# A change to a kernel

A Trainium2 kernel in Tile for eight cores. Each change is traced through the code before it is run; then its result is given, and at the end why.

## The inputs

From the reference program:

~~~python
D_MODEL = 1024
BATCH = 1
SEQ = 512
DEPTH = 1
GRID_W = 64
CTX_LEN = 256
D_A = D_MODEL
HEAD_A = 64
H_A = D_A // HEAD_A
R_W = 64
R_A = 64
R_G = 128
SHIFT_W = 3
GN_EPS = 64e-5
D_B = D_MODEL
CHUNK = 128
G_B = 8
C_B = D_B // G_B
N_EXP = 16
CAP_FACTOR = 2
D_FF = 2 * D_MODEL
N_RWKV = 3 * D_A + 2 * R_W + 2 * R_A + R_G
N_IN = N_RWKV + 2 * D_B + 2 * D_MODEL
ALPHA = (2 * DEPTH) ** 0.25
BETA = (8 * DEPTH) ** -0.25
LN_EPS = 1e-5
kernel_name = "hybrid_rwkv7_gmlp_ecmoe_diffusion_block"
_first_inputs = setup_float32
_narrow_inputs = setup_float32
~~~

The reference program's inputs, by name, type and shape, before any split over the cores:

~~~text
x: bfloat16 [1, 512, 1024]
c: bfloat16 [1, 1024]
ctx: bfloat16 [1, 256, 1024]
c_ctx: bfloat16 [1024]
ada_w: bfloat16 [1, 1024, 6144]
ada_b: bfloat16 [1, 6144]
w_in: bfloat16 [1, 1024, 7552]
shift_conv: bfloat16 [1, 3, 3456]
w0: bfloat16 [1, 2, 1024]
w2: bfloat16 [1, 2, 64, 1024]
a0: bfloat16 [1, 2, 1024]
a2: bfloat16 [1, 2, 64, 1024]
g2: bfloat16 [1, 128, 1024]
k_k: bfloat16 [1, 1024]
k_a: bfloat16 [1, 1024]
r_k: bfloat16 [1, 16, 64]
lnx_g: bfloat16 [1, 1024]
lnx_b: bfloat16 [1, 1024]
sgu_ln_g: bfloat16 [1, 1024]
sgu_ln_b: bfloat16 [1, 1024]
sgu_w: bfloat16 [1, 8, 128, 128]
sgu_b: bfloat16 [1, 8, 128]
w_branch_a: bfloat16 [1, 1024, 1024]
w_branch_b: bfloat16 [1, 1024, 1024]
w_out: bfloat16 [1, 1024, 1024]
ln1_g: bfloat16 [1, 1024]
ln1_b: bfloat16 [1, 1024]
router_w: bfloat16 [1, 1024, 16]
exp_w1: bfloat16 [1, 16, 1024, 2048]
exp_w3: bfloat16 [1, 16, 1024, 2048]
exp_w2: bfloat16 [1, 16, 2048, 1024]
ln2_g: bfloat16 [1, 1024]
ln2_b: bfloat16 [1, 1024]
~~~

## The kernel

This version passes the check below. Parts that the changes do not touch are left out, as marked.

~~~python
import math
import ml_dtypes
import numpy as np
import concourse.bass as bass
import concourse.tile as tile
from concourse import mybir
BF = mybir.dt.bfloat16
F32 = mybir.dt.float32
AF = mybir.ActivationFunctionType
OP = mybir.AluOpType
AX = mybir.AxisListType
ALL8 = ("core_a", "core_b", "hbm")
GROUPS = [list(range(8))]
C0 = math.exp(-0.5)
ALPHA = 2.0 ** 0.25
LN_EPS = 1e-5
GN_EPS = 64e-5
def input_shard_spec():
    last3 = (None, None, ALL8)
    last2 = (None, ALL8)
    return {
        "ada_w": last3,
# ... lines 23 to 40 left out
    }
def _tables():
    p = np.arange(128)[:, None]
    s = p % 64
# ... lines 45 to 61 left out
    hs = np.zeros((128, 64))
# ... lines 63 to 74 left out
def kernel(tc, ins, outs):
    nc = tc.nc
    V, S, G, T = nc.vector, nc.scalar, nc.gpsimd, nc.tensor
# ... lines 78 to 80 left out
    pid = nc.sync.partition_id()
    ins = {k: v[tuple(slice(None) for _ in v.shape)] for k, v in ins.items()}
    with tc.tile_pool(name="pers", bufs=1) as pers, \
         tc.tile_pool(name="ringA", bufs=4) as ringA, \
         tc.tile_pool(name="ps", bufs=8, space=bass.MemoryType.PSUM) as psp:
        def after(a, b):
            tc.add_manual_dep(a.ins, b.ins.name, mybir.DependencyInfo(mybir.DependencyClass.Sync, mybir.DependencyReason.DATA))
        def behind(a, b):
            tc.add_manual_dep(a.ins, b.ins.name, mybir.DependencyInfo(mybir.DependencyClass.NoSync, mybir.DependencyReason.SCHED_ONLY))
        def ps(shape, dt=F32):
            return psp.tile(shape, dt, tag="b", name="psb")
        cb = pers.tile([128, tb.shape[1]], BF, name="cb")
        cf = pers.tile([128, 576], F32, name="cf")
        ident = cb[:, 0:128]
# ... lines 95 to 102 left out
        identf = cf[:, 0:128]
# ... lines 104 to 106 left out
        negh = pers.tile([128, 8], F32, name="negh")
        G.memset(negh[:], -0.5)
        flip = [0]
        def evict(dst, src):
            flip[0] ^= 1
            if flip[0]:
                S.copy(dst, src)
            else:
                V.tensor_copy(dst, src)
        def rsqrt(out, in_, n, p=128):
            G.tensor_tensor(out, in_, negh[0:p, 0:n], OP.pow)
        w1d, w3d, w2d = ins["exp_w1"][0], ins["exp_w3"][0], ins["exp_w2"][0]
# ... lines 119 to 126 left out
        NSLOT = 9
        wtile = []
        wdma = []
        def wload(pool, n):
            for _ in range(n):
                src = wsrc[len(wtile)]
                kn = src.shape[1]
                wt = pool.tile([128, kn, 4096 // kn], BF, tag="w", name="wt")
                wtile.append(wt)
                for j in range(4):
                    ks = slice(kn // 4 * j, kn // 4 * j + kn // 4)
                    di = nc.sync.dma_start(out=wt[:, ks, :], in_=src[:, ks, :])
                    if len(wdma) >= 4:
                        after(di, wdma[-4])
                    wdma.append(di)
        ringB_cm = tc.tile_pool(name="ringB", bufs=4, side="right")
        def tok_T(src3, pool, nm):
            pT = ps([128, 8, 64], BF)
            for r in range(8):
                T.transpose(pT[:, r, :], src3(r), ident[0:64, 0:64])
            sT = pool.tile([128, 8, 64], BF, name=nm)
            V.tensor_copy(sT[:], pT[:])
            return sT
        def wmm(sT, wj):
            pp = ps([128, 512])
            for r in range(8):
                for h in range(2):
                    T.matmul(pp[64 * h:64 * h + 64, :], sT[:, r, :], wbt[2 * wj + r // 4][:, r % 4, 512 * h:512 * h + 512],
                             start=(r == 0), stop=(r == 7), skip_group_check=True)
            return pp
        with tc.tile_pool(name="st", bufs=1) as st:
            crow = st.tile([16, 128], BF, name="crow")
            nc.sync.dma_start(out=crow[0:8, :], in_=ins["c"].rearrange("o (k p) -> (o k) p", p=128))
            nc.sync.dma_start(out=crow[8:16, :], in_=ins["c_ctx"].rearrange("(k p) -> k p", p=128))
            adab = st.tile([2, 768], BF, name="adab")
            nc.sync.dma_start(out=adab[:], in_=ins["ada_b"].broadcast_to([2, 768]))
            G.dma_start(out=cb[:, 0:256], in_=tb_d[:, 0:256])
            mid_cm = tc.tile_pool(name="mid", bufs=1)
            mid = mid_cm.__enter__()
            early_cm = tc.tile_pool(name="early", bufs=1, side="right")
            early = early_cm.__enter__()
            hT = early.tile([128, 8, 768], BF, name="hT")
            win2 = early.tile([128, 8, 512], BF, name="win2")
            xt = early.tile([128, 6, 1024], BF, tag="xt", name="xt")
# ... lines 171 to 173 left out
            ada = early.tile([128, 8, 768], BF, tag="ada", name="ada")
# ... lines 175 to 180 left out
            win = early.tile([128, 8, 768], BF, name="win")
            nc.sync.dma_start(out=win[:, :, 384:768], in_=win_d[:, :, 3072:3456])
            rows = st.tile([32, 128], BF, name="rows")
            G.memset(rows[:], 0.0)
            csil = st.tile([16, 128], F32, name="csil")
            S.activation(csil[:], crow[:], AF.Sigmoid)
            crs = st.tile([16, 128], BF, name="crs")
            V.tensor_tensor(crs[:], csil[:], crow[:], OP.mult)
            stt = st.tile([128, 6, 2, 6], F32, name="stt")
            mv = st.tile([128, 6, 2], F32, name="mv")
            ve = st.tile([128, 6], F32, name="ve")
            rs = st.tile([128, 6], F32, name="rs")
# ... lines 193 to 202 left out
            cs = st.tile([128, 2, 8], BF, name="cs")
# ... lines 204 to 209 left out
            modsb = st.tile([2, 768], BF, name="modsb")
            V.tensor_tensor(modsb[:, 0:512], pm0[:], adab[:, 0:512], OP.add)
            modi = V.tensor_tensor(modsb[:, 512:768], pm1[:], adab[:, 512:768], OP.add)
            modall = early.tile([2, 8, 768], BF, name="modall")
            mb = pers.tile([128, 4, 512], BF, name="mb")
            sel2 = st.tile([2, 64], BF, name="sel2")
            G.memset(sel2[:], 0.0)
            G.memset(sel2[0:1, :], 1.0)
            pts = []
            def htrans(k):
                pt = ps([128, 768], BF)
                for i in (4, 5, 0, 1, 2, 3):
                    T.transpose(pt[:, 128 * i:128 * i + 128], xt[:, i, 128 * k:128 * k + 128], ident)
                pts.append(pt)
            def hevict(k):
                pt = pts[k]
                if k % 2 == 0:
                    S.activation(hT[:, k, 0:512], pt[:, 0:512], AF.Identity, bias=mcol[:, k, 0:1], scale=mcol[:, 8 + k, 0:1])
                    S.activation(hT[:, k, 512:768], pt[:, 512:768], AF.Identity, bias=mcol[:, k, 1:2], scale=mcol[:, 8 + k, 1:2])
                else:
                    V.tensor_scalar(hT[:, k, 0:512], pt[:, 0:512], mcol[:, 8 + k, 0:1], mcol[:, k, 0:1], OP.mult, OP.add)
                    V.tensor_scalar(hT[:, k, 512:768], pt[:, 512:768], mcol[:, 8 + k, 1:2], mcol[:, k, 1:2], OP.mult, OP.add)
            for k in range(4):
                htrans(k)
            with tc.collective(replica_groups=GROUPS, shared_outs=[modall[:]], sems=1) as cc:
                inc = cc.remote_dma_broadcast_einops(modall[:], modsb[:], remote_sem=cc.sems[0], repeat="R p f -> S p R f")
                cc.wait_inc(cc.sems[0], inc, acquire=[modall[:]])
            modf = modall[:].rearrange("p r f -> p (r f)")
            shc = ins["shift_conv"][0]
# ... lines 239 to 252 left out
            w2s = st.tile([128, 128], BF, name="w2s")
            nc.sync.dma_start(out=w2s[:], in_=ins["w2"][0].rearrange("d r c -> (d r) c"))
            a2s = st.tile([128, 128], BF, name="a2s")
# ... lines 256 to 260 left out
            g2s = st.tile([128, 128], BF, name="g2s")
            nc.sync.dma_start(out=g2s[:], in_=ins["g2"][0])
            sguw = st.tile([128, 128], BF, name="sguw")
            nc.sync.dma_start(out=sguw[:], in_=ins["sgu_w"][0, 0])
            bvec = st.tile([128, 4, 128], BF, name="bvec")
# ... lines 266 to 272 left out
            def wbload(n):
                for _ in range(n):
                    src = wbsrc[len(wbt)]
                    wt = ringA.tile([128, 4, 1024], BF, tag="w", name="wb")
                    wbt.append(wt)
                    for j in range(2):
                        nc.sync.dma_start(out=wt[:, 2 * j:2 * j + 2, :], in_=src[:, 2 * j:2 * j + 2, :])
# ... lines 280 to 283 left out
            mcol = st.tile([128, 16, 2], F32, name="mcol")
# ... lines 285 to 290 left out
            zp = early.tile([128, 6, 772], BF, name="zp")
            for c0 in (0, 513, 514, 771):
                G.memset(zp[:, :, c0:c0 + 1], 0.0)
            kS = st.tile([128, 768], BF, name="kS")
            vS = st.tile([128, 768], BF, name="vS")
            rS = st.tile([128, 512], BF, name="rS")
            dwT = early.tile([128, 768], BF, name="dwT")
            daT = early.tile([128, 768], BF, name="daT")
            dgT = st.tile([128, 512], BF, name="dgT")
            XC = ((0, 512), (512, 768))
            sg, aa, lastsig = [], [], []
            def projA(c):
                px = ps([128, 512])
                for k in range(8):
                    T.matmul(px[:], win[:, k, 128 * c:128 * c + 128], hT[:, k, 0:512], start=(k == 0), stop=(k == 7))
                S.copy(zp[:, c, 1:513], px[:])
                if c in (0, 5):
                    return
                pcx = ps([128, 256])
                for k in range(8):
                    T.matmul(pcx[:], win[:, k, 128 * c:128 * c + 128], hT[:, k, 512:768], start=(k == 0), stop=(k == 7))
                V.tensor_copy(zp[:, c, 515:771], pcx[:])
            def projB(c, put):
                for lo, hi in XC if c not in (0, 5) else XC[:1]:
                    sx = ps([128, hi - lo])
                    o = 0 if lo == 0 else 514
                    for j in range(3):
                        T.matmul(sx[:], diag[:, 3 * c + j, :], zp[:, c, o + j:o + j + hi - lo], start=(j == 0), stop=(j == 2))
                    put(lo, hi, sx)
            def decay(d):
                sgt = early.tile([128, 768], F32, name=f"sg{d}")
                at = early.tile([128, 768], BF, name=f"aa{d}")
                for lo, hi in XC:
                    pw = ps([128, hi - lo])
                    T.matmul(pw[:], w2s[64 * d:64 * d + 64, :], dwT[64 * d:64 * d + 64, lo:hi], start=True, stop=True)
                    S.activation(sgt[:, lo:hi], pw[:], AF.Sigmoid, bias=col[:, 18 + d:19 + d])
                    pa = ps([128, hi - lo])
                    T.matmul(pa[:], a2s[64 * d:64 * d + 64, :], daT[64 * d:64 * d + 64, lo:hi], start=True, stop=True)
                    lastsig.append(S.activation(at[:, lo:hi], pa[:], AF.Sigmoid, bias=col[:, 20 + d:21 + d]))
                sg.append(sgt)
                aa.append(at)
            def modrows():
                for j in range(4):
                    pr = ps([128, 512])
                    for h in range(2):
                        T.matmul(pr[64 * h:64 * h + 64, :], sel2[:], modf[:, 2048 + 1024 * j + 512 * h:2560 + 1024 * j + 512 * h], start=True, stop=True)
                    V.tensor_scalar(mb[:, j, :], pr[:], 1.0 if j == 2 else 0.0, None, OP.add)
# ... lines 338 to 341 left out
            col = st.tile([128, 32], F32, name="col")
            V.tensor_copy(col[:], prow[:])
            omka = st.tile([128, 1], F32, name="omka")
            V.tensor_scalar(omka[:], col[:, 23:24], -1.0, 1.0, OP.mult, OP.add)
            diag = early.tile([128, 18, 128], BF, name="diag")
# ... lines 347 to 357 left out
            tF = early.tile([128, 4, 768], F32, tag="ada", name="tF")
            tB = early.tile([128, 8, 768], BF, tag="xt", name="tB")
# ... lines 360 to 380 left out
            xsrc = st.tile([128, 4, 384], BF, name="xsrc")
            uv = st.tile([128, 4, 256], F32, name="uv")
            ef = st.tile([128, 4, 256], BF, name="ef")
            vst = st.tile([128, 4, 6], F32, name="vst")
            vmv = st.tile([128, 4, 2], F32, name="vmv")
# ... lines 386 to 392 left out
            cmask = mid.tile([128, 768], BF, name="cmask")
            G.memset(cmask[:], 1.0)
            G.memset(cmask[:].rearrange("p (n t) -> p n t", t=64)[:, :, 0:1], 0.0)
            rk = mid.tile([128, 512], BF, name="rk")
            PC = mid.tile([128, 2, 12], F32, name="PC")
            KR, BT, KT, Z, Bt, Kt = [], [], [], [], [], []
            ch3 = lambda t: t.rearrange("p (n t) -> p n t", t=64)
            for d in range(2):
# ... lines 401 to 419 left out
                if d == 0:
                    er = mid.tile([128, 512], BF, name="er_")
# ... lines 422 to 424 left out
                kr = mid.tile([128, 2, 768], BF, name=f"kr{d}")
                bt = mid.tile([128, 768], BF, name=f"bt{d}")
                kt = mid.tile([128, 768], BF, name=f"kt{d}")
# ... lines 428 to 432 left out
                V.tensor_tensor(bt[:], tm[:], e2[:], OP.mult)
                V.tensor_scalar(tm2[:], aa[d][:], col[:, 23:24], omka[:], OP.mult, OP.add)
                V.tensor_tensor(tm2[:], tm2[:], kS[:], OP.mult)
                if d == 0:
                    V.scalar_tensor_tensor(rk[:], tm2[:, 0:512], col[:, 24:25], rS[:], OP.mult, OP.mult)
                V.tensor_tensor(kt[:], tm2[:], e2[:], OP.mult)
                KR.append(kr); BT.append(bt); KT.append(kt)
            early_cm.__exit__(None, None, None)
            rw_cm = tc.tile_pool(name="rw", bufs=1, reuse_waits="tile")
            rw = rw_cm.__enter__()
            ringB = ringB_cm.__enter__()
            wload(ringB, 4)
            HP = (slice(0, 64), slice(64, 128))
            AT = [rw.tile([128, 2, 6, 4, 64], BF, name=f"AT{d}") for d in range(2)]
            AA = rw.tile([128, 2, 2, 6, 64], BF, name="AA")
            XT = rw.tile([128, 2, 2, 6, 64], BF, name="XT")
            XX = rw.tile([128, 2, 2, 6, 64], BF, name="XX")
            GTs = [rw.tile([128, 2, 2, 6, 64], BF, name=f"GT{q}") for q in range(4)]
            for q in range(4):
                S.activation(GTs[q][:].rearrange("p a b c e -> p (a b c e)"), cb[:, 0:1536], AF.Copy, scale=0.0)
            bc6 = lambda m: m.unsqueeze(1).to_broadcast([128, 6, 64])
            def warm(t, n):
                if n:
                    T.matmul(t[:, 0:n], ident, cb[:, 256:256 + n], start=True, stop=True, skip_group_check=True)
            def psw_(n=0):
                t = ps([128, 512])
                warm(t[:], n)
                return t
            def couple(d, h, src, a0):
                hp = HP[h]
                pA = psw_(256 if a0 == 0 else 0)
                pv4 = pA[:].rearrange("p (i a t) -> p i a t", i=4, a=2)
                for i in range(4):
                    for c in range(2):
                        tk = slice(128 * i + 64 * c, 128 * i + 64 * c + 64)
                        T.matmul(pv4[HP[c], i, :, :], src[d][hp, tk], KR[d][hp, :, tk], start=True, stop=True, skip_group_check=True)
                dst = AT[d][:, h, 0:4, a0:a0 + 2, :].rearrange("p i a t -> p i (a t)")
                msk = mk[d][:, 64 * a0:64 * a0 + 128].unsqueeze(1).to_broadcast([128, 4, 128])
                pv3 = pv4.rearrange("p i a t -> p i (a t)")
                if a0 == 0:
                    V.tensor_tensor(dst, pv3, msk, OP.mult)
                else:
                    S.copy(dst, pv3)
                    G.tensor_tensor(dst, dst, msk, OP.mult)
                pC = psw_()
                pc3 = pC[:, 0:128].rearrange("p (i t) -> p i t", i=2)
                for ii in range(2):
                    for c in range(2):
                        tk = slice(512 + 128 * ii + 64 * c, 512 + 128 * ii + 64 * c + 64)
                        T.matmul(pc3[HP[c], ii, :], src[d][hp, tk], KR[d][hp, 0, tk], start=True, stop=True, skip_group_check=True)
                V.tensor_tensor(AT[d][:, h, 4:6, a0, :], pc3, msk[:, 0:2, 0:64], OP.mult)
            for d in range(2):
                for h in range(2):
# ... lines 486 to 488 left out
                    for i in range(6):
                        for c in range(2):
                            tk = slice(128 * i + 64 * c, 128 * i + 64 * c + 64)
                            T.matmul(pa3[HP[c], i, :], KR[d][hp, 0, tk], BT[d][hp, tk], start=True, stop=True, skip_group_check=True)
                    V.tensor_tensor(AA[:, d, h, :, :], pa3, bc6(mkT[d]), OP.mult)
                    G.tensor_tensor(XX[:, d, h, :, :], AA[:, d, h, :, :], bc6(pairm), OP.mult)
                for h in range(2):
                    G.tensor_tensor(XX[:, d, h, :, :], XX[:, d, h, :, :], bc6(identd), OP.add)
                for h in range(2):
                    couple(d, h, BT, 0)
                    V.tensor_tensor(XT[:, d, h, :, :], AT[d][:, h, :, 0, :], bc6(identd), OP.add)
            for d in range(2):
                for h in range(2):
                    couple(d, h, KT, 2)
            vtok = mid.tile([128, 6, 128], BF, name="vtok")
            jobs = []
            def tokmajor(src, dst):
                pt = ps([128, 6, 128], BF)
                for i in range(6):
                    T.transpose(pt[:, i, :], src[:, 128 * i:128 * i + 128], ident)
                S.copy(dst, pt[:])
            for d in range(2):
                Z.append(mid.tile([128, 6, 256], BF, name=f"z{d}"))
                Bt.append(mid.tile([128, 6, 128], BF, name=f"btk{d}"))
                Kt.append(mid.tile([128, 6, 128], BF, name=f"ktk{d}"))
            jobs.append((vS[:], vtok[:]))
            for d in range(2):
                jobs.append((KR[d][:, 0, :], Z[d][:, :, 0:128]))
            for d in range(2):
                jobs.append((BT[d][:], Bt[d][:]))
            for d in range(2):
                jobs.append((KT[d][:], Kt[d][:]))
# ... lines 521 to 526 left out
            for lv in range(5):
                GT = GTs[lv % 4]
                bsz = 2 << lv
                nb = 32 // bsz
                def half(ap, w):
                    if len(ap.shape) == 2:
                        return ap.rearrange("p (n w b) -> p n w b", w=2, b=bsz)[:, :, w, :]
                    return ap.rearrange("p i (n w b) -> p i n w b", w=2, b=bsz)[:, :, :, w, :]
# ... lines 535 to 545 left out
                for d in range(2):
                    for h in range(2):
# ... lines 548 to 550 left out
                        for i in range(6):
                            for q in HP:
                                T.matmul(px_[q, i, :], XX[q, d, h, i, :], half(GT[q, d, h, i, :], 1 - d), start=False, stop=True, skip_group_check=True)
                        S.copy(half(XT[:, d, h, :, :], 1 - d), blk(px_[:]))
                        if lv < 4:
                            py_ = ps([128, 6, 32])
                            pe = h == 1
                            if pe:
                                for q in HP:
                                    T.matmul(py_[q], ident[q, q], half(XX[q, d, h, :, :], d), start=True, stop=False, skip_group_check=True)
                            for i in range(6):
                                for q in HP:
                                    T.matmul(py_[q, i, :], GT[q, d, h, i, :], half(XX[q, d, h, i, :], d), start=not pe, stop=True, skip_group_check=True)
                            if pe:
                                S.copy(half(XX[:, d, h, :, :], d), blk(py_[:]))
                            else:
                                V.tensor_tensor(half(XX[:, d, h, :, :], d), half(XX[:, d, h, :, :], d), blk(py_[:]), OP.add)
                if lv == 3:
                    psw = ps([128, 128], BF)
                    T.transpose(psw[:], sguw[:], ident)
                    sguT = st.tile([128, 128], BF, name="sguT")
                    V.tensor_scalar(sguT[:], psw[:], 0.5, None, OP.mult)
                    hsb = st.tile([128, 1], F32, name="hsb")
                    V.tensor_scalar(hsb[:], col[:, 25:26], 0.5, None, OP.mult)
                    pvg = ps([128, 4, 2])
                    T.transpose(pvg[:].rearrange("p a b -> p (a b)"), vsall[:, 0, :], identf[0:8, 0:8])
                    vg = st.tile([128, 4, 2], F32, name="vg")
                    V.tensor_scalar(vg[:], pvg[:], 0.125, None, OP.mult)
                    vm2 = st.tile([128, 4], F32, name="vm2")
                    V.tensor_tensor(vm2[:], vg[:, :, 0], vg[:, :, 0], OP.mult)
                    V.tensor_tensor(vm2[:], vg[:, :, 1], vm2[:], OP.subtract)
                    V.tensor_scalar(vm2[:], vm2[:], 0.0, 4.0 * LN_EPS, OP.max, OP.add)
                    vrs = st.tile([128, 4], F32, name="vrs")
                    rsqrt(vrs[:], vm2[:], 4)
                    vn = st.tile([128, 4, 128], BF, name="vn")
                    for i in range(4):
                        G.tensor_scalar(uv[:, i, 128:256], uv[:, i, 128:256], vg[:, i, 0:1], vrs[:, i:i + 1], OP.subtract, OP.mult)
                    G.tensor_tensor(uv[:, :, 128:256], uv[:, :, 128:256], bvec[:, 2:3, :].to_broadcast([128, 4, 128]), OP.mult)
                    G.tensor_tensor(vn[:], uv[:, :, 128:256], bvec[:, 3:4, :].to_broadcast([128, 4, 128]), OP.add)
                if lv == 1:
                    for i in range(4):
                        V.scalar_tensor_tensor(uv[:, i, :], uv[:, i, :], 1.0, ef[:, i, :], OP.add, OP.mult)
                        V.bn_stats(vst[:, i, :], uv[:, i, 128:256])
                        V.bn_aggr(vmv[:, i, :], vst[:, i, :])
                    vsq = st.tile([128, 4], F32, name="vsq")
                    vstat = st.tile([128, 4, 2], F32, name="vstat")
# ... lines 597 to 599 left out
                    pvs = ps([8, 128])
                    T.transpose(pvs[:], vstat[:].rearrange("p a b -> p (a b)"), identf)
                    vsT = st.tile([8, 128], F32, name="vsT")
                    V.tensor_copy(vsT[:], pvs[:])
                    vsall = st.tile([8, 8, 128], F32, name="vsall")
                    with tc.collective(replica_groups=GROUPS, shared_outs=[vsall[:]], sems=1) as cc:
                        inc = cc.remote_dma_broadcast_einops(vsall[:], vsT[:], remote_sem=cc.sems[0], repeat="R p f -> S p R f")
                        cc.wait_inc(cc.sems[0], inc, acquire=[vsall[:]])
                    for w in (4, 2, 1):
                        G.tensor_tensor(vsall[:, 0:w, :], vsall[:, 0:w, :], vsall[:, w:2 * w, :], OP.add)
                if lv == 0:
                    for d in range(2):
                        for i0, n in ((0, 4), (4, 2)):
                            pA = ps([128, 4, 128])
                            for i in range(n):
                                for h in range(2):
                                    for q in HP:
                                        T.matmul(pA[q, i, 64 * h:64 * h + 64], AT[d][q, h, i0 + i, 2, :],
                                                 vtok[q, i0 + i, 64 * h:64 * h + 64], start=True, stop=True)
                            S.copy(Z[d][:, i0:i0 + n, 128:256], pA[:, 0:n, :])
            for d in range(2):
                for i2 in range(3):
                    pz = ps([128, 2, 2, 128])
                    zv = Z[d][:, 2 * i2:2 * i2 + 2, :].rearrange("p i (a b) -> p i a b", a=2)
                    for i in range(2):
                        for h in range(2):
                            hs = slice(64 * h, 64 * h + 64)
                            for q in HP:
                                T.matmul(pz[q, i, :, hs], XT[q, d, h, 2 * i2 + i, :], zv[q, i, :, hs], start=True, stop=True)
                    evict(zv, pz[:])
            Md = rw.tile([128, 2, 2, 6, 64], BF, name="Md")
            for d in range(2):
                for c in range(2):
                    q = HP[c]
                    pM = ps([128, 6, 64])
                    for i in range(6):
                        for h in range(2):
                            hs = HP[h]
                            T.matmul(pM[hs, i, :], Z[d][q, i, hs], Bt[d][q, i, hs], start=True, stop=True)
                    evict(Md[:, d, c, :, :], pM[:])
            Q = rw.tile([128, 2, 4, 2, 64], BF, name="Q")
            for d in range(2):
                for c in range(2):
                    q = HP[c]
                    pQ = ps([128, 4, 64])
                    for i in range(4):
                        for h in range(2):
                            T.matmul(pQ[HP[h], i, :], Z[d][q, i, HP[h]], AT[d][q, h, i, 1, :], start=True, stop=True)
                    V.tensor_tensor(Q[:, d, :, c, :], pQ[:], KR[d][:, 1, 0:512].rearrange("p (a c b) -> p a c b", a=4, c=2)[:, :, c, :], OP.add)
            NP = rw.tile([128, 2, 2, 6, 64], BF, name="NP")
            for d in range(2):
                for c in range(2):
                    q = HP[c]
                    pn = ps([128, 6, 64])
                    for i in range(6):
                        for h in range(2):
                            hs = HP[h]
                            T.matmul(pn[hs, i, :], Kt[d][q, i, hs], vtok[q, i, hs], start=True, stop=False)
                            T.matmul(pn[hs, i, :], Bt[d][q, i, hs], Z[d][q, i, 128 + 64 * h:192 + 64 * h], start=False, stop=True)
                    V.tensor_tensor(NP[:, d, c, :, :], pn[:], PC[:, d, :].rearrange("p (i c) -> p i c", c=2)[:, :, c:c + 1].to_broadcast([128, 6, 64]), OP.mult)
            pyg = ps([128, 4, 128])
            for i in range(4):
                T.matmul(pyg[:, i, :], sguT[:], vn[:, i, :], start=True, stop=True)
            V.scalar_tensor_tensor(xsrc[:, :, 256:384], pyg[:], hsb[:], uv[:, :, 0:128], OP.add, OP.mult)
            xg = pers.tile([64, 8, 384], BF, name="xg")
            with tc.collective(replica_groups=GROUPS, shared_outs=[xg[:]], sems=1) as cc:
                inc = cc.remote_dma_broadcast_einops(
                    xg[:], xsrc[:],
                    remote_sem=cc.sems[0], rearrange="R (S p) i c -> S (i p) R c")
                cc.wait_inc(cc.sems[0], inc, acquire=[xg[:]])
            pY = []
            for h in range(2):
                py = ps([128, 4, 64])
                pY.append(py)
                for i in range(4):
                    for d in range(2):
                        for c in range(2):
                            q = HP[c]
                            T.matmul(py[q, i, :], AT[d][q, h, i, 1, :], Z[d][q, i, 128 + 64 * h:192 + 64 * h],
                                     start=(i + d == 0), stop=False, skip_group_check=True)
                            T.matmul(py[q, i, :], AT[d][q, h, i, 3, :], vtok[q, i, HP[h]], start=False, stop=False, skip_group_check=True)
            mg = pers.tile([128, 512], BF, name="mg")
            gts = pers.tile([128, 4, 256], BF, name="gts")
            for h in range(2):
                nc.sync.dma_start(out=gts[64 * h:64 * h + 64, :, :], in_=xg[:, 4 * h:4 * h + 4, 0:256])
            xo = pers.tile([128, 512], BF, name="xo")
            for i in range(4):
                for h in range(2):
                    nc.sync.dma_start(out=xo[64 * h + 16 * i:64 * h + 16 * i + 16, :],
                                      in_=ins["x"][0, bass.ds(pid * 16 + 128 * i, 16), 512 * h:512 * h + 512])
            pb = ps([128, 4, 2])
            for i in range(4):
                T.matmul(pb[:, i, :], rk[:, 128 * i:128 * i + 128], hones, start=True, stop=True)
            bon = rw.tile([128, 8], F32, name="bon")
            S.copy(bon[:], pb[:].rearrange("p a b -> p (a b)"))
            pg = ps([128, 4, 128])
            for i in range(4):
                T.matmul(pg[:, i, :], dgT[:, 128 * i:128 * i + 128], g2s[:], start=True, stop=True)
            pgs = rw.tile([128, 4, 128], F32, name="pgs")
            S.copy(pgs[:], pg[:])
            bv = rw.tile([128, 8, 64], F32, name="bv")
            gp = rw.tile([128, 4, 128], F32, name="gp")
            bvf = bv[:].rearrange("p (a h) v -> p a (h v)", h=2)
            G.tensor_tensor(bv[:], vtok[:, 0:4, :].rearrange("p a (h v) -> p (a h) v", h=2), bon[:].unsqueeze(2).to_broadcast([128, 8, 64]), OP.mult)
            G.tensor_tensor(bvf, bvf, bvec[:, 1:2, :].to_broadcast([128, 4, 128]), OP.add)
            G.tensor_tensor(gp[:], pgs[:], bvec[:, 0:1, :].to_broadcast([128, 4, 128]), OP.mult)
            G.tensor_tensor(bvf, bvf, pgs[:], OP.mult)
            STx = rw.tile([128, 2, 12, 64], BF, name="STx")
            order = {0: [8, 9, 10, 11, 0, 1, 2, 3, 4, 5, 6, 7], 1: [11, 10, 9, 8, 7, 6, 5, 4, 3, 2, 1, 0]}
            prev = [None, None]
            for s in range(11):
                for d in range(2):
                    ch = order[d][s]
                    i, c = ch // 2, ch % 2
                    dst = STx[:, d, order[d][s + 1], :]
                    if s == 0:
                        V.tensor_copy(dst, NP[:, d, c, i, :])
                    else:
                        pS = ps([128, 64])
                        for hs in HP:
                            T.matmul(pS[hs, :], ident[hs, hs], prev[d][hs, :], start=True, stop=False, skip_group_check=True)
                            T.matmul(pS[hs, :], Md[hs, d, c, i, :], prev[d][hs, :], start=False, stop=True, skip_group_check=True)
                        V.scalar_tensor_tensor(dst, pS[:], PC[:, d, ch:ch + 1], NP[:, d, c, i, :], OP.mult, OP.add)
                    prev[d] = dst
            for h in range(2):
                hs = HP[h]
                for d in range(2):
                    for ch in order[d][4:]:
                        i, c = ch // 2, ch % 2
                        T.matmul(pY[h][HP[c], i, :], Q[hs, d, i, c, :], STx[hs, d, ch, :],
                                 start=False, stop=(d == 1), skip_group_check=True)
            pB = wmm(tok_T(lambda r: xg[:, r, 256:384], pers, "sT0"), 0)
            mgi = V.tensor_tensor(mg[:].rearrange("p (r c) -> p r c", c=128), pB[:].rearrange("p (r c) -> p r c", c=128), gts[:, :, 128:256], OP.mult)
            wbload(2)
            gst = rw.tile([128, 8, 6], F32, name="gst")
            gmv = rw.tile([128, 8, 2], F32, name="gmv")
            yr = rw.tile([128, 8], F32, name="yr")
            yc = rw.tile([128, 4, 2, 64], F32, name="yc")
            ynb = rw.tile([128, 4], F32, name="ynb")
            for h in range(2):
                q4 = slice(4 * h, 4 * h + 4)
                for i in range(4):
                    V.bn_stats(gst[:, 4 * h + i, :], pY[h][:, i, :])
                for i in range(4):
                    V.bn_aggr(gmv[:, 4 * h + i, :], gst[:, 4 * h + i, :])
                V.tensor_scalar(yr[:, q4], gmv[:, q4, 1], GN_EPS, None, OP.add)
                rsqrt(yr[:, q4], yr[:, q4], 4)
            for i in range(4):
                V.tensor_scalar(yc[:, i, 0, :], pY[0][:, i, :], gmv[:, i, 0:1], yr[:, i:i + 1], OP.subtract, OP.mult)
# ... lines 749 to 753 left out
            ya = st.tile([128, 4, 128], BF, name="ya")
# ... lines 755 to 758 left out
            yax = pers.tile([64, 8, 128], BF, name="yax")
            with tc.collective(replica_groups=GROUPS, shared_outs=[yax[:]], sems=1) as cc:
                inc = cc.remote_dma_broadcast_einops(
                    yax[:], ya[:],
                    remote_sem=cc.sems[0], rearrange="R (S p) i c -> S (i p) R c")
                cc.wait_inc(cc.sems[0], inc, acquire=[yax[:]])
        late_cm = tc.tile_pool(name="late", bufs=1)
        late = late_cm.__enter__()
        x1 = late.tile([128, 512], F32, name="x1")
        h2 = late.tile([128, 512], BF, name="h2")
        lnv = late.tile([128, 4, 512], BF, name="lnv")
# ... lines 770 to 772 left out
        rwt = late.tile([128, 8, 16], BF, name="rwt")
        S.dma_start(out=rwt[:], in_=ins["router_w"][0].rearrange("(k p) e -> p k e", p=128))
        selT = late.tile([128, 4, 128], BF, name="selT")
        ye = late.tile([128, 1024], BF, name="ye")
        part = late.tile([128, 4, 2, 512], BF, name="part")
        afx = late.tile([2, 512], F32, name="afx")
        h2all = late.tile([128, 4, 1024], BF, name="h2all")
        ringC_cm = tc.tile_pool(name="ringC", bufs=NSLOT)
        ringC = ringC_cm.__enter__()
        wload(ringC, NSLOT)
        def ln_rows(pool, src, tmp, out_, gi, bi, tag):
            bst = pool.tile([128, 6], F32, name=f"bst{tag}")
            bmv = pool.tile([128, 2], F32, name=f"bmv{tag}")
            bms = pool.tile([128, 2], F32, name=f"bms{tag}")
            bvr = pool.tile([128, 1], F32, name=f"bvr{tag}")
# ... lines 788 to 800 left out
        def half_T(pool, src, nm):
            res = pool.tile([128, 8, 64], BF, name=nm)
            for h in range(2):
                pT = ps([128, 4, 64], BF)
                for r in range(4):
                    T.transpose(pT[:, r, :], src[64 * h:64 * h + 64, 128 * r:128 * r + 128], ident[64 * h:64 * h + 64, 64 * h:64 * h + 64])
                (S.copy if h else V.tensor_copy)(res[:, 4 * h:4 * h + 4, :], pT[:])
            return res
        with tc.tile_pool(name="mix", bufs=1) as mx:
            tmpm = mx.tile([128, 512], F32, name="tmpm")
            mgb = mx.tile([128, 512], BF, name="mgb")
# ... lines 812 to 824 left out
            nmx = mx.tile([64, 1], F32, name="nmx")
            V.reduce_max(nmx[:], pl[:], axis=AX.X)
            V.tensor_scalar(nmx[:], nmx[:], -1.0, None, OP.mult)
            af = mx.tile([64, 16], F32, name="af")
            asum = mx.tile([64, 1], F32, name="asum")
# ... lines 830 to 834 left out
            afT = mx.tile([16, 64], F32, name="afT")
            V.tensor_copy(afT[:], paT[:])
            with tc.collective(replica_groups=GROUPS, shared_outs=[afx[:], h2all[:]], sems=2) as cc:
# ... lines 838 to 842 left out
                i1 = cc.remote_dma_broadcast_einops(afx[:], afT[:], remote_sem=cc.sems[1], rearrange="R (S e) (i p) -> S e (i R p)", sizes={"p": 16})
                cc.wait_inc(cc.sems[0], i0, acquire=[h2all[:]])
                cc.wait_inc(cc.sems[1], i1, acquire=[afx[:]])
        with tc.tile_pool(name="moe", bufs=1) as me:
            pcl = ps([128, 4, 2])
            for i in range(4):
                T.transpose(pcl[:, i, :], afx[:, 128 * i:128 * i + 128], identf[0:2, 0:2])
            acol = me.tile([128, 2, 4], F32, name="acol")
# ... lines 851 to 856 left out
            r1 = me.tile([128, 2, 4], F32, name="r1")
            junks = [me.tile([128, 512], BF, name=f"junk{q}") for q in range(6)]
            rcs = [me.tile([128, 4, 3], F32, name=f"rc{e}") for e in range(2)]
            for e in range(2):
                G.memset(rcs[e][:], 0.0)
            jn = [0]
            def jk(a, b):
                jn[0] += 1
                return junks[jn[0] % 6][:, a:b]
            sel = me.tile([128, 4, 2, 64], BF, name="sel")
            selg = me.tile([128, 4, 2, 64], BF, name="selg")
# ... lines 868 to 878 left out
            xeT = me.tile([128, 8, 128], BF, name="xeT")
# ... lines 880 to 885 left out
            hid = me.tile([128, 2048], BF, name="hid")
            hidT = me.tile([128, 16, 128], BF, name="hidT")
            sl1 = me.tile([128, 512], F32, name="sl1")
            def hid_T(f):
                ph = ps([128, 4, 128], BF)
                for k in range(4):
                    T.transpose(ph[:, k, :], hid[:, 128 * (4 * f + k):128 * (4 * f + k) + 128], ident)
                V.tensor_copy(hidT[:, 4 * f:4 * f + 4, :], ph[:])
# ... lines 894 to 930 left out
        with tc.tile_pool(name="fin", bufs=1) as me:
            prx = me.tile([128, 8, 512], BF, name="prx")
            with tc.collective(replica_groups=GROUPS, shared_outs=[prx[:]], sems=2) as cc:
# ... lines 934 to 936 left out
                for h in range(2):
                    cc.wait_inc(cc.sems[h], incs[h], acquire=[prx[64 * h:64 * h + 64, :, :]])
            fo = me.tile([128, 512], F32, name="fo")
            pf = ps([128, 512])
# ... lines 941 to 946 left out
            ob = me.tile([128, 512], BF, name="ob")
            ln_rows(me, fo[:], fo[:], ob[:], lnv[:, 2, :], lnv[:, 3, :], "c")
            oall = me.tile([128, 4, 2, 512], BF, name="oall")
            with tc.collective(replica_groups=GROUPS, shared_outs=[oall[:]], sems=1) as cc:
                inc = 0
                for h in range(2):
                    inc += cc.remote_dma_broadcast_einops(oall[:, :, h, :], ob[64 * h:64 * h + 64, :], remote_sem=cc.sems[0],
                                                          repeat="R (i p) c -> S (R p) i c", sizes={"p": 16})
                cc.wait_inc(cc.sems[0], inc, acquire=[oall[:]])
            od = outs[0][0].rearrange("(i q) f -> q i f", q=128)
            ov = oall[:].rearrange("p i h c -> p i (h c)")
# ... lines 958 to 962 left out
~~~

## The check

Each version is built for the chip and then run in the instruction-level simulator with its race detector on. The run must end, and the outputs must be finite and agree with the reference within bounds. A version can fail by a data race, a semaphore race, a deadlock, NaN or inf, wrong values, a read of memory that it has not written, or a refusal by the build. The simulator fills memory that was never written with NaN and refuses most reads of bytes that still belong to an earlier tile. Tile gives a tile its slot at its first write; tiles of one tag take their slots in the order in which the code first writes them, while other ready work may be reordered; a deadlock over slots is found when the kernel is built. The race detector takes semaphore waits and drains, with what follows from them, as order. Queue order serves between TensorE's matmuls and transposes, except in the row-tile case below; on another engine it does not order a compute instruction's write after an earlier compute instruction's read, whatever the distance. It also counts as data races, when nothing orders them, two engines on one PSUM bank and 32-partition quadrant, reads included; two matmuls from different row tiles of one tiling mode into one bank and quadrant; and two Pool instructions in which different Q7 cores both read or both write the same 16 partitions, the cores being counted from each operand's start partition. A wait on an engine's compute instruction covers its earlier compute instructions. Most reads of SBUF or PSUM bytes last written under another tensor's name are refused, padding included.

## Change 1, to the kernel above

~~~diff
--- before.py
+++ after.py
@@ -448,8 +448,12 @@
             XT = rw.tile([128, 2, 2, 6, 64], BF, name="XT")
             XX = rw.tile([128, 2, 2, 6, 64], BF, name="XX")
             GTs = [rw.tile([128, 2, 2, 6, 64], BF, name=f"GT{q}") for q in range(4)]
-            for q in range(4):
-                S.activation(GTs[q][:].rearrange("p a b c e -> p (a b c e)"), cb[:, 0:1536], AF.Copy, scale=0.0)
+            def gzero(q):
+                b = 2 << q
+                for d in range(2):
+                    gv = GTs[q][:, d].rearrange("p h i (n w b) -> p (h i n) w b", w=2, b=b)[:, :, d, :]
+                    S.activation(gv, cb[:, 0:384].rearrange("p (x b) -> p x b", b=b), AF.Copy, scale=0.0)
+            gzero(0)
             bc6 = lambda m: m.unsqueeze(1).to_broadcast([128, 6, 64])
             def warm(t, n):
                 if n:
@@ -500,6 +504,8 @@
             for d in range(2):
                 for h in range(2):
                     couple(d, h, KT, 2)
+            for q in range(1, 4):
+                gzero(q)
             vtok = mid.tile([128, 6, 128], BF, name="vtok")
             jobs = []
             def tokmajor(src, dst):
@@ -565,28 +571,6 @@
                                 S.copy(half(XX[:, d, h, :, :], d), blk(py_[:]))
                             else:
                                 V.tensor_tensor(half(XX[:, d, h, :, :], d), half(XX[:, d, h, :, :], d), blk(py_[:]), OP.add)
-                if lv == 3:
-                    psw = ps([128, 128], BF)
-                    T.transpose(psw[:], sguw[:], ident)
-                    sguT = st.tile([128, 128], BF, name="sguT")
-                    V.tensor_scalar(sguT[:], psw[:], 0.5, None, OP.mult)
-                    hsb = st.tile([128, 1], F32, name="hsb")
-                    V.tensor_scalar(hsb[:], col[:, 25:26], 0.5, None, OP.mult)
-                    pvg = ps([128, 4, 2])
-                    T.transpose(pvg[:].rearrange("p a b -> p (a b)"), vsall[:, 0, :], identf[0:8, 0:8])
-                    vg = st.tile([128, 4, 2], F32, name="vg")
-                    V.tensor_scalar(vg[:], pvg[:], 0.125, None, OP.mult)
-                    vm2 = st.tile([128, 4], F32, name="vm2")
-                    V.tensor_tensor(vm2[:], vg[:, :, 0], vg[:, :, 0], OP.mult)
-                    V.tensor_tensor(vm2[:], vg[:, :, 1], vm2[:], OP.subtract)
-                    V.tensor_scalar(vm2[:], vm2[:], 0.0, 4.0 * LN_EPS, OP.max, OP.add)
-                    vrs = st.tile([128, 4], F32, name="vrs")
-                    rsqrt(vrs[:], vm2[:], 4)
-                    vn = st.tile([128, 4, 128], BF, name="vn")
-                    for i in range(4):
-                        G.tensor_scalar(uv[:, i, 128:256], uv[:, i, 128:256], vg[:, i, 0:1], vrs[:, i:i + 1], OP.subtract, OP.mult)
-                    G.tensor_tensor(uv[:, :, 128:256], uv[:, :, 128:256], bvec[:, 2:3, :].to_broadcast([128, 4, 128]), OP.mult)
-                    G.tensor_tensor(vn[:], uv[:, :, 128:256], bvec[:, 3:4, :].to_broadcast([128, 4, 128]), OP.add)
                 if lv == 1:
                     for i in range(4):
                         V.scalar_tensor_tensor(uv[:, i, :], uv[:, i, :], 1.0, ef[:, i, :], OP.add, OP.mult)
@@ -627,6 +611,24 @@
                             for q in HP:
                                 T.matmul(pz[q, i, :, hs], XT[q, d, h, 2 * i2 + i, :], zv[q, i, :, hs], start=True, stop=True)
                     evict(zv, pz[:])
+            psw = ps([128, 128], BF)
+            T.transpose(psw[:], sguw[:], ident)
+            sguT = st.tile([128, 128], BF, name="sguT")
+            V.tensor_scalar(sguT[:], psw[:], 0.5, None, OP.mult)
+            hsb = st.tile([128, 1], F32, name="hsb")
+            V.tensor_scalar(hsb[:], col[:, 25:26], 0.5, None, OP.mult)
+            pvg = ps([128, 4, 2])
+            T.transpose(pvg[:].rearrange("p a b -> p (a b)"), vsall[:, 0, :], identf[0:8, 0:8])
+            vg = st.tile([128, 4, 2], F32, name="vg")
+            V.tensor_scalar(vg[:], pvg[:], 0.125, None, OP.mult)
+            vm2 = st.tile([128, 4], F32, name="vm2")
+            V.tensor_tensor(vm2[:], vg[:, :, 0], vg[:, :, 0], OP.mult)
+            V.tensor_tensor(vm2[:], vg[:, :, 1], vm2[:], OP.subtract)
+            V.tensor_scalar(vm2[:], vm2[:], 0.0, 4.0 * LN_EPS, OP.max, OP.add)
+            vrs = st.tile([128, 4], F32, name="vrs")
+            rsqrt(vrs[:], vm2[:], 4)
+            vnb = st.tile([128, 4], F32, name="vnb")
+            V.scalar_tensor_tensor(vnb[:], vg[:, :, 0], -1.0, vrs[:], OP.mult, OP.mult)
             Md = rw.tile([128, 2, 2, 6, 64], BF, name="Md")
             for d in range(2):
                 for c in range(2):
@@ -645,48 +647,16 @@
                     for i in range(4):
                         for h in range(2):
                             T.matmul(pQ[HP[h], i, :], Z[d][q, i, HP[h]], AT[d][q, h, i, 1, :], start=True, stop=True)
-                    V.tensor_tensor(Q[:, d, :, c, :], pQ[:], KR[d][:, 1, 0:512].rearrange("p (a c b) -> p a c b", a=4, c=2)[:, :, c, :], OP.add)
-            NP = rw.tile([128, 2, 2, 6, 64], BF, name="NP")
-            for d in range(2):
-                for c in range(2):
-                    q = HP[c]
-                    pn = ps([128, 6, 64])
-                    for i in range(6):
-                        for h in range(2):
-                            hs = HP[h]
-                            T.matmul(pn[hs, i, :], Kt[d][q, i, hs], vtok[q, i, hs], start=True, stop=False)
-                            T.matmul(pn[hs, i, :], Bt[d][q, i, hs], Z[d][q, i, 128 + 64 * h:192 + 64 * h], start=False, stop=True)
-                    V.tensor_tensor(NP[:, d, c, :, :], pn[:], PC[:, d, :].rearrange("p (i c) -> p i c", c=2)[:, :, c:c + 1].to_broadcast([128, 6, 64]), OP.mult)
-            pyg = ps([128, 4, 128])
+                    if c == 0:
+                        V.tensor_tensor(Q[:, d, :, c, :], pQ[:], KR[d][:, 1, 0:512].rearrange("p (a c b) -> p a c b", a=4, c=2)[:, :, c, :], OP.add)
+                    else:
+                        S.copy(Q[:, d, :, c, :], pQ[:])
+                        G.tensor_tensor(Q[:, d, :, c, :], Q[:, d, :, c, :], KR[d][:, 1, 0:512].rearrange("p (a c b) -> p a c b", a=4, c=2)[:, :, c, :], OP.add)
+            vn = st.tile([128, 4, 128], BF, name="vn")
             for i in range(4):
-                T.matmul(pyg[:, i, :], sguT[:], vn[:, i, :], start=True, stop=True)
-            V.scalar_tensor_tensor(xsrc[:, :, 256:384], pyg[:], hsb[:], uv[:, :, 0:128], OP.add, OP.mult)
-            xg = pers.tile([64, 8, 384], BF, name="xg")
-            with tc.collective(replica_groups=GROUPS, shared_outs=[xg[:]], sems=1) as cc:
-                inc = cc.remote_dma_broadcast_einops(
-                    xg[:], xsrc[:],
-                    remote_sem=cc.sems[0], rearrange="R (S p) i c -> S (i p) R c")
-                cc.wait_inc(cc.sems[0], inc, acquire=[xg[:]])
-            pY = []
-            for h in range(2):
-                py = ps([128, 4, 64])
-                pY.append(py)
-                for i in range(4):
-                    for d in range(2):
-                        for c in range(2):
-                            q = HP[c]
-                            T.matmul(py[q, i, :], AT[d][q, h, i, 1, :], Z[d][q, i, 128 + 64 * h:192 + 64 * h],
-                                     start=(i + d == 0), stop=False, skip_group_check=True)
-                            T.matmul(py[q, i, :], AT[d][q, h, i, 3, :], vtok[q, i, HP[h]], start=False, stop=False, skip_group_check=True)
-            mg = pers.tile([128, 512], BF, name="mg")
-            gts = pers.tile([128, 4, 256], BF, name="gts")
-            for h in range(2):
-                nc.sync.dma_start(out=gts[64 * h:64 * h + 64, :, :], in_=xg[:, 4 * h:4 * h + 4, 0:256])
-            xo = pers.tile([128, 512], BF, name="xo")
-            for i in range(4):
-                for h in range(2):
-                    nc.sync.dma_start(out=xo[64 * h + 16 * i:64 * h + 16 * i + 16, :],
-                                      in_=ins["x"][0, bass.ds(pid * 16 + 128 * i, 16), 512 * h:512 * h + 512])
+                S.activation(uv[:, i, 128:256], uv[:, i, 128:256], AF.Identity, bias=vnb[:, i:i + 1], scale=vrs[:, i:i + 1])
+            G.tensor_tensor(uv[:, :, 128:256], uv[:, :, 128:256], bvec[:, 2:3, :].to_broadcast([128, 4, 128]), OP.mult)
+            G.tensor_tensor(vn[:], uv[:, :, 128:256], bvec[:, 3:4, :].to_broadcast([128, 4, 128]), OP.add)
             pb = ps([128, 4, 2])
             for i in range(4):
                 T.matmul(pb[:, i, :], rk[:, 128 * i:128 * i + 128], hones, start=True, stop=True)
@@ -704,6 +674,26 @@
             G.tensor_tensor(bvf, bvf, bvec[:, 1:2, :].to_broadcast([128, 4, 128]), OP.add)
             G.tensor_tensor(gp[:], pgs[:], bvec[:, 0:1, :].to_broadcast([128, 4, 128]), OP.mult)
             G.tensor_tensor(bvf, bvf, pgs[:], OP.mult)
+            pY = []
+            for h in range(2):
+                py = ps([128, 4, 64])
+                pY.append(py)
+                for i in range(4):
+                    for d in range(2):
+                        for c in range(2):
+                            q = HP[c]
+                            T.matmul(py[q, i, :], AT[d][q, h, i, 1, :], Z[d][q, i, 128 + 64 * h:192 + 64 * h],
+                                     start=(i + d == 0), stop=False, skip_group_check=True)
+                            T.matmul(py[q, i, :], AT[d][q, h, i, 3, :], vtok[q, i, HP[h]], start=False, stop=False, skip_group_check=True)
+            pN = [[ps([128, 6, 64]) for c in range(2)] for d in range(2)]
+            for d in range(2):
+                for c in range(2):
+                    q = HP[c]
+                    for i in range(6):
+                        for h in range(2):
+                            hs = HP[h]
+                            T.matmul(pN[d][c][hs, i, :], Kt[d][q, i, hs], vtok[q, i, hs], start=True, stop=False, skip_group_check=True)
+                            T.matmul(pN[d][c][hs, i, :], Bt[d][q, i, hs], Z[d][q, i, 128 + 64 * h:192 + 64 * h], start=False, stop=False, skip_group_check=True)
             STx = rw.tile([128, 2, 12, 64], BF, name="STx")
             order = {0: [8, 9, 10, 11, 0, 1, 2, 3, 4, 5, 6, 7], 1: [11, 10, 9, 8, 7, 6, 5, 4, 3, 2, 1, 0]}
             prev = [None, None]
@@ -712,15 +702,24 @@
                     ch = order[d][s]
                     i, c = ch // 2, ch % 2
                     dst = STx[:, d, order[d][s + 1], :]
-                    if s == 0:
-                        V.tensor_copy(dst, NP[:, d, c, i, :])
-                    else:
-                        pS = ps([128, 64])
+                    if s > 0:
                         for hs in HP:
-                            T.matmul(pS[hs, :], ident[hs, hs], prev[d][hs, :], start=True, stop=False, skip_group_check=True)
-                            T.matmul(pS[hs, :], Md[hs, d, c, i, :], prev[d][hs, :], start=False, stop=True, skip_group_check=True)
-                        V.scalar_tensor_tensor(dst, pS[:], PC[:, d, ch:ch + 1], NP[:, d, c, i, :], OP.mult, OP.add)
+                            T.matmul(pN[d][c][hs, i, :], ident[hs, hs], prev[d][hs, :], start=False, stop=False, skip_group_check=True)
+                        for hs in HP:
+                            T.matmul(pN[d][c][hs, i, :], Md[hs, d, c, i, :], prev[d][hs, :], start=False, stop=True, skip_group_check=True)
+                    V.tensor_scalar(dst, pN[d][c][:, i, :], PC[:, d, ch:ch + 1], None, OP.mult)
                     prev[d] = dst
+                if s == 3:
+                    pyg = ps([128, 4, 128])
+                    for i in range(4):
+                        T.matmul(pyg[:, i, :], sguT[:], vn[:, i, :], start=True, stop=True)
+                    V.scalar_tensor_tensor(xsrc[:, :, 256:384], pyg[:], hsb[:], uv[:, :, 0:128], OP.add, OP.mult)
+                    xg = pers.tile([64, 8, 384], BF, name="xg")
+                    with tc.collective(replica_groups=GROUPS, shared_outs=[xg[:]], sems=1) as cc:
+                        inc = cc.remote_dma_broadcast_einops(
+                            xg[:], xsrc[:],
+                            remote_sem=cc.sems[0], rearrange="R (S p) i c -> S (i p) R c")
+                        cc.wait_inc(cc.sems[0], inc, acquire=[xg[:]])
             for h in range(2):
                 hs = HP[h]
                 for d in range(2):
@@ -728,6 +727,15 @@
                         i, c = ch // 2, ch % 2
                         T.matmul(pY[h][HP[c], i, :], Q[hs, d, i, c, :], STx[hs, d, ch, :],
                                  start=False, stop=(d == 1), skip_group_check=True)
+            mg = pers.tile([128, 512], BF, name="mg")
+            gts = pers.tile([128, 4, 256], BF, name="gts")
+            for h in range(2):
+                nc.sync.dma_start(out=gts[64 * h:64 * h + 64, :, :], in_=xg[:, 4 * h:4 * h + 4, 0:256])
+            xo = pers.tile([128, 512], BF, name="xo")
+            for i in range(4):
+                for h in range(2):
+                    nc.sync.dma_start(out=xo[64 * h + 16 * i:64 * h + 16 * i + 16, :],
+                                      in_=ins["x"][0, bass.ds(pid * 16 + 128 * i, 16), 512 * h:512 * h + 512])
             pB = wmm(tok_T(lambda r: xg[:, r, 256:384], pers, "sT0"), 0)
             mgi = V.tensor_tensor(mg[:].rearrange("p (r c) -> p r c", c=128), pB[:].rearrange("p (r c) -> p r c", c=128), gts[:, :, 128:256], OP.mult)
             wbload(2)
~~~

### Trace

1. The diff, in order.
 - `GTs` zeroing becomes `gzero(q)`: one half of each `GTs[q]`, q=0 early, q=1..3 after `couple`.
 - The `lv == 3` block moves after the `evict(zv, pz[:])` loop; `vnb` is new, and `vn` is formed later.
 - `Q` for c=1 goes through `S.copy` and a Pool add.
 - The `NP` tile and its four Vector evictions go. The `uv` normalisation moves to ScalarE.
 - `pY` moves after the `gp`/`bvf` work. Four PSUM tiles `pN[d][c]` are filled and stay open.
 - The scan accumulates into `pN[d][c][:, i, :]` instead of a fresh `pS`. `pyg` and the `xg` collective run at s=3.
 - `mg`, `gts` and `xo` move after the last `pY` matmuls.

2. `gzero`: is a byte left that a matmul reads unwritten? For q=0, b=2, `(n w b)` gives n=16, so x is 12·16=192 and 192·2=384, matching `cb[:, 0:384]`. For q=3, b=16, n=2, x=24 and 24·16=384. It zeroes half w=d; `half(GT..., 1 - d)` is the half that px_ uses. Level 4 reuses `GTs[0]` with bsz=32, but py_ is under `if lv < 4`, so only half 1-d of it is read. The writes of half 1-d are in left-out lines. On printed lines this is consistent.

3. Moved normalisation. `vnb = vg0 * -1 * vrs`, then Identity with scale `vrs` and bias `vnb` gives (uv - mean)·vrs, the old formula. The bias and scale are `[128,1]` fp32 columns, legal for ACTIVATE. `sguT`, `hsb` and `vn` are written before `pyg` at s=3. `vsall` is gathered at lv 1, before its moved read. No fault follows.

4. `Q` for c=1: ScalarE reads PSUM into SBUF, and Pool then reads two SBUF operands. Pool never touches PSUM here. Tile puts the read after the copy. This closes.

5. PSUM slots: two `pY` plus four `pN` make six of eight live tiles. `pyg` takes a seventh and is freed by its Vector read; `pT` and `pp` then use the free pair. The last V read of `pN` comes at s=10, and nothing earlier demands a ninth live tile. No deadlock.

6. Written bits in `pN`. For each i and h: `Kt... start=True`, then `Bt... start=False`. By the Trainium skill's PSUM page, a `first_mm` matmul clears the bits of the whole 2 KiB bank over the quadrants it writes, not only of its columns. `pN[d][c]` is 6·64·4=1536 bytes, one bank.
 - i=0, h=0: bits of columns 0..63 set on partitions 0-63.
 - i=1, h=0: `start=True` clears those, then sets columns 64..127.
 - i=5: only columns 320..383 remain set in each half.
 The data remain. In the old code each group was complete before the next start, so this did no harm.

7. Does the scan need these bits? Take s=1, d=0: ch=9, i=4, c=1. The `ident` matmul with `start=False` meets clear bits in column block 4, so it overwrites Kt·v + Bt·Z with `prev`. Then `Md` adds. The result is PC·(prev + Md·prev), with the NP term lost. At d=1, s=1, ch=10 is i=5, whose bits are set, so it is right; at s=2, ch=9, i=4 loses its term. Of each direction's ten accumulating trips nearly all lose it: d=0 meets i=5 at s=2 and s=3, and d=1 only at s=1. At s=0 no matmul runs and the value is right. So the states are finite but lack most of their inputs. The pY code, with `start=(i + d == 0)`, avoids exactly this.

8. Row tiles in `pN`. Is each bank and quadrant written by one row tile only? In the fill, the contraction is over `q = HP[c]`, so the row tile is c, and the output is `hs` for both h. In the scan the contraction is over `hs`, so the row tile is h, with output `hs`. For h != c the two differ, with 64-row, 64-column tiles in both. The removed `pS` was written by the scan alone.

9. Does any wait order them? Follow s=1, d=0, `hs=HP[0]`: a row-tile-0 write to `pN[0][1]`, partitions 0-63. The fill of `pN[0][1]` wrote those partitions from row tile 64. The scan matmul reads `prev[0]`, so it waits for V's `tensor_scalar` of s=0, d=0. That one reads `pN[0][0]` (ch=8, c=0) and waits for the last fill of `pN[0][0]`, which precedes the fill of `pN[0][1]` in PE order. A wait on an instruction covers earlier ones, not later ones.

10. Other waits: V's s=0, d=1 reads `pN[1][1]`, which would cover all fills, but the d=0 matmul needs only V's earlier instruction. `Md` was evicted before any fill. No V read of `pN[0][1]` precedes s=1, so no bank dependency with V helps. Between lie the 48 fills of `pN[1][0]` and `pN[1][1]`, all 64-row tiles, and queue order does not serve across row tiles of one tiling mode in one bank and quadrant. Between two TensorE writes Tile gives queue order only. The removed `NP` evictions were the waits on each fill; nothing takes their place.

11. Contrast with two neighbours. The s=1, d=1 write to `pN[1][0]` waits for V at s=0, d=1, which follows `pN[1][1]`, so it is covered. The final `pY` matmuls also change row tile, but they wait on late `STx` values, whose V ops wait on scan matmuls after the `pY` fill. The unordered pair is the d=0 one at s=1.

12. The collective at s=3: `xsrc[:, :, 256:384]` is written before the send, and `xg` is read by `gts` and `tok_T` after `wait_inc`. The `xo` DMAs only move. No fault.

13. Weighing. Two faults stand: the unordered row-tile writes in `pN[0][1]`, and the lost NP terms. The race is met during the run, at the second scan trip; the wrong values would appear at the comparison afterwards. The forecast is a data race first, with wrong values as the alternative if the detector finds an order that the printed lines do not show.

Verdict before the run: it fails with a data race (chance of passing: 3 in 100).

### Result

The version failed with a data race.

~~~text
concourse.bass_interp.WorkerRaceCondition: Worker process crashed during simulation: 1 (exit code 1), 2 (exit code 1), 3 (exit code 1), 4 (exit code 1), 5 (exit code 1), 6 (exit code 1), 7 (exit code 1), 8 (exit code 1)
Worker 1 raised bass_rust.PsumBankConflict: PSUM bank conflict (core 0): PE WRITE(psb_2211) and the earlier PE WRITE(psb_2211) both use PSUM bank 4, partitions 0-31, and nothing orders them: the earlier instruction is PE instruction #2920 and engine PE is only synchronized with PE instructions through #2876. PSUM collision: two Tensor Engine matmuls from different row tiles (stationary operands at SBUF partitions 64 and 0, tiling mode 64x64) write the same PSUM bank quadrant (partitions 0-63 and 0-63) without ordering. The PE array runs different row tiles of one tiling mode concurrently; on t [cut]
Prior Instruction I-2259 :  PE Matmult out=[dt.float32@psb_2211_set+320:[[384, 64], [1, 64]]] in=[dt.bfloat16@z0_949_set+99712:[[1536, 64], [1, 64]], dt.bfloat16@btk0_950_set+49792:[[768, 64], [1, 64]]] start_tensor_calc=False stop_tensor_calc=False tile_size=(64, 64) tile_position=(64, 0) ldweights=False  layer=timed_kernel
Current Instruction I-2313 :  PE Matmult wait:S[DVE_88]>=175 out=[dt.float32@psb_2211_set+256:[[384, 64], [1, 64]]] in=[dt.bfloat16@STx_2310_set+576:[[1536, 64], [1, 64]], dt.bfloat16@cb_105_set:[[1856, 64], [1, 64]]] start_tensor_calc=False stop_tensor_calc=False tile_size=(64, 64) tile_position=(0, 0) ldweights=False  layer=timed_kernel
Prior Instruction Traceback:
File "kernel.py", line 696, in kernel
T.matmul(pN[d][c][hs, i, :], Bt[d][q, i, hs], Z[d][q, i, 128 + 64 * h:192 + 64 * h], start=False, stop=False, skip_group_check=True)
~~~

## Trying a fix

Steps 8 to 10 found this: #2920 is the i=5, h=0 `Bt` fill of `pN[0][1]` (psb_2211+320), from row tile 64; I-2313, row tile 0, is ordered only through #2876, `pN[0][0]`'s last fill. The message's end is cut. Steps 6 and 7's cleared bits are mended too.

~~~diff
--- before.py
+++ after.py
@@ -688,10 +688,10 @@
             pN = [[ps([128, 6, 64]) for c in range(2)] for d in range(2)]
             for d in range(2):
-                for c in range(2):
+                for c in (1 - d, d):
                     q = HP[c]
                     for i in range(6):
                         for h in range(2):
                             hs = HP[h]
-                            T.matmul(pN[d][c][hs, i, :], Kt[d][q, i, hs], vtok[q, i, hs], start=True, stop=False, skip_group_check=True)
+                            T.matmul(pN[d][c][hs, i, :], Kt[d][q, i, hs], vtok[q, i, hs], start=(i == 0), stop=False, skip_group_check=True)
                             T.matmul(pN[d][c][hs, i, :], Bt[d][q, i, hs], Z[d][q, i, 128 + 64 * h:192 + 64 * h], start=False, stop=False, skip_group_check=True)
             STx = rw.tile([128, 2, 12, 64], BF, name="STx")
~~~

Each direction now fills last the bank that its s=0 Vector read uses, so that read's wait covers both banks before the s=1 matmuls. One start per bank and half leaves all six column blocks' bits set, so the scan adds to them. Six PSUM tiles stay live as before. The risk is a scheduler that moves fills, or a later fault in the moved work that this race hid; both look small. Chance of passing: 82 in 100.

The patched version passed the check.

The run confirms that the two changed lines together pass; neither was tested alone, and the patched version was not run on a chip. The `(1 - d, d)` order is a cure by a real semaphore wait. At d=0 the s=0 Vector read now also waits for the 24 fills of `pN[0][1]`. Nothing of the change is lost. For the bits, zeroing `pN` first with no `start=True` would also do on trn2.

## Why change 1 failed

The deciding rule, in the check and the message, is that PE queue order does not serve between matmuls from different row tiles of one tiling mode into one bank and quadrant. In the earlier kernel the `NP` evictions closed each `pn`, and the scan wrote its own `pS`.

The second fault's rule is that a start clears the written bits of its whole bank and quadrants, so none may fall there between a fill and a later matmul that must add to it.

The Trainium skill's PSUM page reports error 1004 for such row-tile writes at four or more columns; here there are 64. Whether this pair overlaps on a chip is not run: 50 fills stand between them in code order, and matmuls start and complete in program order.

The trace in hindsight. Steps 8 to 10 decided it and hold. The count of 48 later fills holds too (24 per tile).

Steps 6 and 7 named a second fault. By the code, d=0 would lose the term on 8 of 10 trips and d=1 on 9. The patched version removes it with `start=(i == 0)`; its wrong values are not run, since the race stopped the simulation first. Step 2 rested partly on left-out lines. The patched version leaves what steps 2 to 5 and 12 cover as it was, except for the order of the `pN` fills, and its pass settles their doubts for the simulator.

To carry over. When a change turns a PSUM tile evicted after its fill into an accumulator that later matmuls extend, compare the contraction partitions of both writers per quadrant and, where the row tiles differ, find the wait that covers the last fill. Check too that no `start=True` falls in a bank and quadrant between a write and a later matmul that must add to it.
